# A change to a kernel

A Trainium2 kernel in raw Bass. Each change is traced through the code before it is run; then its result is given, and at the end why.

## The inputs

From the reference program:

~~~python
D_MODEL = 2048
BATCH = 1
SEQ = 256
DEPTH = 1
N_MIXERS = 4
GROUP_WIDTH = D_MODEL // N_MIXERS
N_HEADS_GLA = 4
N_HEADS_GDN = 4
N_POOL_GROUPS = 4
N_HEADS_FOX = 4
HEAD_DIM = GROUP_WIDTH // 4
GLA_KEY_DIM = HEAD_DIM // 2
GLA_GATE_RANK = 16
GLA_GATE_TAU = 16.0
GDN_CONV = 4
POOL_WINDOWS = (2, 4, 8, 16)
POOL_GROUP_DIM = GROUP_WIDTH // N_POOL_GROUPS
CHUNK = 64
FOX_BLOCK = 128
D_FF = 256 * int(math.ceil(8 * D_MODEL / 3 / 256))
FFN_CONV = 3
EPS = 1e-6
IN_SPLITS = (
    N_HEADS_GLA * GLA_KEY_DIM,
    N_HEADS_GLA * GLA_KEY_DIM,
    GROUP_WIDTH,
    GROUP_WIDTH,
    GLA_GATE_RANK,
    3 * GROUP_WIDTH,
    GROUP_WIDTH,
    N_HEADS_GDN,
    N_HEADS_GDN,
    GROUP_WIDTH,
    GROUP_WIDTH,
    GROUP_WIDTH,
    GROUP_WIDTH,
    N_HEADS_FOX,
)
IN_WIDTH = sum(IN_SPLITS)
SPLIT_IDX = tuple(sum(IN_SPLITS[:i + 1]) for i in range(len(IN_SPLITS) - 1))
HEAD_DIM_2 = 64
NSA_HEADS = 16
NSA_KV_HEADS = 2
NSA_HPG = NSA_HEADS // NSA_KV_HEADS
NEG = -1e30
def setup_inputs(seed=0):
    out = dict(first_inputs(seed))
    for name, value in second_inputs(seed + 1).items():
        if name != "x":
            out[name + "_2"] = value
    return out
def setup_inputs(seed=0):
    import zlib
    import numpy as np
    out = dict(_drawn_inputs(seed))
    spreads = {}
    factors = {'gla_w_lr': 3.4,
     'gla_b_lr': 8.0,
     'gla_norm': 4.491,
     'gdn_a_log': 6.163,
     'gdn_norm': 5.134,
     'pool_scale': 3.726,
     'fox_f_bias': 116.848,
     'ffn_conv_b': 8.0,
     'attn_norm_2': 7.218,
     'cmp_pos_k_2': 8.0,
     'sinks_2': 38.136,
     'ffn_norm_2': 41.7,
     'final_norm_2': 22.082,
     'cmp_pos_v_2': 8.0}
    for name, (base, spread) in spreads.items():
        noise = np.random.default_rng([zlib.crc32(name.encode()), seed]).standard_normal(out[name].shape)
        drawn = base * np.exp(spread * noise) if base else spread * noise
        out[name] = jnp.asarray(drawn.astype(out[name].dtype))
    for name, factor in factors.items():
        out[name] = (out[name] * factor).astype(out[name].dtype)
    return out
~~~

## The kernel

This version passes the check below. Parts that the changes do not touch are left out, as marked.

~~~python
from contextlib import ExitStack
import concourse.bass as bass
import numpy as np
from concourse import mybir
ALU = mybir.AluOpType
ACT = mybir.ActivationFunctionType
F32 = mybir.dt.float32
I32 = mybir.dt.int32
U32 = mybir.dt.uint32
X_AXIS = mybir.AxisListType.X
P = 128
T = 256
NT = T // P
D = 2048
KT = D // P
NB = 512
SLOTS = 4
KS = KT // SLOTS
HD = 128
DK = 64
CH = 64
# ... lines 22 to 34 left out
BLK = {}
_b = 0
for _n, _c in (("in1", 12), ("out1", 4), ("up", 22), ("down", 22), ("in2", 7), ("out2", 8), ("wq", 4)):
    BLK[_n] = _b
# ... lines 39 to 45 left out
VEC = {
# ... lines 47 to 54 left out
def tables():
# ... lines 56 to 58 left out
    cols = {}
# ... lines 60 to 69 left out
    row, col = i[:, None] % CH, np.arange(CH)[None, :]
# ... lines 71 to 95 left out
    at, off = {}, 0
    for name, c in cols.items():
        at[name] = (off, c.shape[1])
        off += c.shape[1]
    return at, np.concatenate([np.asarray(c, np.float32) for c in cols.values()], axis=1)
TAB_AT, TAB = tables()
# ... lines 102 to 114 stand in the diff
}
STEPS |= {f"load{s}": ((f"mod_slot{s}", 12 * 2 * 16), (f"row{s}", 0)) for s in range(4)}
STEPS |= {f"reuse{s}": ((name, n), (f"free{s}", 0)) for s, (name, n) in enumerate((
    ("pair_diff", 4), ("pair_exp", 4), ("pair_q", 4), ("pair_used", 4), ("inv_off", 5), ("inv_x", 10), ("inv_x_out", 10), ("inv_delta", 10)))}
STEPS |= {"reuse8": (("inv_new", 10), ("weights", 0))}
# ... lines 120 to 122 left out
        self.eng, self.at, self.own, self.n, self.turn = eng, at, own, {}, None
    def __call__(self, ins, name=None, wait=True):
# ... lines 125 to 131 left out
        self.per, self.turn, self.before = per, i, dict(self.n)
# ... lines 133 to 138 left out
def build(nc, a, out, scratch, shifted):
    ctx = ExitStack()
    sb = lambda n, s, d=F32: ctx.enter_context(nc.sbuf_tensor(n, s, d))
    sems = {}
    def sem(name):
        name = STEP_OF[name][0] if name in STEP_OF else name
        if name not in sems:
            sems[name] = ctx.enter_context(nc.semaphore(name))
        return sems[name]
    def at(name, n):
        return sem(name), n + STEP_OF[name][1] if name in STEP_OF else n
    tab = sb("tab", [P, TAB.shape[1]])
    tb = lambda name, w=None: tab[:, TAB_AT[name][0]:TAB_AT[name][0] + (w or TAB_AT[name][1])]
    ident = tb("ident")
# ... lines 153 to 155 left out
    vc = lambda name, k=0, n=1: vcols[:, VEC[name][0], VEC[name][1] + k:VEC[name][1] + k + n]
    small = sb("small", [P, 4 + 4 + 4 + 16])
    x = sb("x", [P, NT, D])
    ring = sb("ring", [P, SLOTS, KS, NB])
    hT = sb("hT", [P, KT, T])
    yT = sb("yT", [P, KT, T])
    xs = yT[:].rearrange("p k t -> p (k t)").rearrange("p (t d) -> p t d", t=NT)
# ... lines 163 to 166 left out
    stat = sb("stat", [P, 32])
    arena = sb("arena", [P, 12800])
    ps = ctx.enter_context(nc.psum_tensor("ps", [P, 8, NB], F32))
# ... lines 170 to 207 left out
    TURNS = [(FOX_Q, P, 2, "act"), (FOX_Q + 256, P, 2, "act"), (FOX_K, P, 2, "vec"), (FOX_K + 256, P, 2, "vec"),
# ... lines 209 to 229 left out
    DOWN_BANK = ({"P1": 4, "P2": 2, "P3": 0, "P4": 6, "P5": 5, "P6": 3, "P7": 1}, {"P1": 7, "P2": 4, "P3": 2, "P4": 3, "P5": 1, "P6": 5, "P7": 0})
    down_slot = lambda step: at(f"slot{step % SLOTS}", 16 * BLK["down"] + 32 * (step // SLOTS + 1))
    down_used = lambda steps: at("unit_used", DOWN_BASE + 2 * steps)
    PARTS = 7
# ... lines 234 to 245 left out
    PAIRS_K = KS // 2
# ... lines 247 to 254 left out
    up_p1 = vrows[:].rearrange("p a b -> p (a b)").rearrange("p (m n) -> p m n", m=2)
    up_slot_used = lambda q: at("unit_used", UP_BASE + q)
    up_in = lambda q: at(f"slot{q % SLOTS}", 16 * (BLK["up"] + q // SLOTS + 1))
    OUT2_HALF = KT // 2
    OUT2_STEPS = 2 * OUT2_HALF
    OUT2_BASE = SLOTS * BLK["out2"]
    OUT2_BANK = ({"P1": 0, "P2": 3, "P3": 4, "P4": 6, "P5": 1, "P6": 5, "P7": 2}, {"P1": 7, "P2": 0, "P3": 3, "P4": 5, "P5": 2, "P6": 1, "P7": 4})
    out2_slot = lambda step: at(f"slot{step % SLOTS}", 16 * BLK["out2"] + 32 * (step // SLOTS + 1))
    out2_used = lambda steps: at("unit_used", OUT2_BASE + 2 * steps)
    out2_t = lambda step, n: at("out2_sums", 4 * step + n + (1 if step >= 2 else 0) + (PARTS if step > OUT2_HALF else 0))
    out2_part = lambda half, n: at("out2_sums", 1 + 4 * (OUT2_HALF + 1 if half == 0 else OUT2_STEPS) + PARTS * half + n)
# ... lines 266 to 272 stand in the diff
    UNITS = [(t, br) for t in range(NT) for br in BRANCHES]
    NU = len(UNITS)
    at_unit = lambda i, past, u: i * NU + (past * NU + u)
    kv_head = lambda past, u: (past + u // NU) // 4
# ... lines 277 to 280 left out
    in2_cols = lambda pos: slice(NB * IN2[pos], min(NB * IN2[pos] + NB, W2))
# ... lines 282 to 291 left out
    HEADS, TOP = 8, 16
    PICKS = HEADS * TOP
    SIDES = 2 * HEADS
    peer = carve(arena[:], {"q": (2, 2, T), "score": (HEADS, 2, P), "sum": (1, TOP * TOP), "hot": (TOP, TOP), "val": (2, TOP), "at_f": (2, TOP),
                            "hi_f": (1, TOP), "lo_f": (1, TOP), "e1": (1, TOP), "e2": (1, TOP)})
    later = gates[:, 0, :].rearrange("p (c n) -> p c n", n=P)
# ... lines 298 to 301 left out
    EARLY = 4
# ... lines 303 to 313 left out
    wq_first = [near_rows[q].rearrange("p (k n) -> p k n", n=NB) for q in range(SLOTS)]
# ... lines 315 to 322 left out
    def _(sp):
# ... lines 324 to 326 left out
        def slot_load(view, u, s, first, cols, w, turn=0):
            if not first:
                sp.wait_ge(*at("unit_used", turn + (u + s - SLOTS + 1)))
            sp.dma_start(ring[:, s, :, 0:w], view[:, KS * s:KS * (s + 1), cols]).then_inc(sem(f"slot{s}"), 16)
# ... lines 331 to 350 left out
        def first_load(q, b):
            if q:
                sp.wait_ge(*at("unit_used", SLOTS * (q - 1) + b + 1))
            sp.dma_start(ring[:, b, :, 0:FIRST], w1v["w_in"][:, KS * q:KS * (q + 1), FIRST * b:FIRST * (b + 1)]).then_inc(sem(f"slot{b}"), 16)
        def in2_loads(first, end):
            for b in range(first, end):
                w = min(NB, W2 - NB * IN2[b])
                for q in range(SLOTS):
                    if b:
                        slot_load(w1v["w_in_2"], (BLK["in2"] + b) * SLOTS, q, False, in2_cols(b), w)
                    else:
                        sp.wait_ge(*down_used(DOWN_STEPS - SLOTS + q + 1))
                        sp.dma_start(ring[:, q, :, 0:w], w1v["w_in_2"][:, KS * IN2_ORDER[q]:KS * (IN2_ORDER[q] + 1), in2_cols(b)]).then_inc(sem(f"slot{q}"), 16)
# ... lines 364 to 375 left out
        sp.wait_ge(*at("unit_used", SLOTS * BLK["out1"]))
        load("mixer_w_in", w_lr, a["gla_w_lr"])
        load("mixer_w_in", pool["pw"], a["pool_w"].rearrange("g c d -> c g d"))
        def out1_load(u):
            b, part = OUT1[u]
            if u >= SLOTS:
                sp.wait_ge(*at("unit_used", SLOTS * BLK["out1"] + u - SLOTS + 1))
            sp.dma_start(ring[:, u % SLOTS, :, :], w1v["w_out"][:, KS * part:KS * (part + 1), NB * b:NB * (b + 1)]).then_inc(sem(f"slot{u % SLOTS}"), 16)
# ... lines 384 to 387 left out
        for half in range(2):
# ... lines 389 to 400 left out
        for step in range(DOWN_STEPS):
# ... lines 402 to 422 left out
        for step in range(OUT2_STEPS):
# ... lines 424 to 451 left out
    def _(pool_eng):
        def mod_load(cols, j):
            pool_eng.dma_start(mod["ring"][:, j % 4], w_mod[:, 2 * j:2 * j + 2, cols]).then_inc(sem(f"mod_slot{j % 4}"), 16)
# ... lines 455 to 502 left out
        def scaled(i, past, u):
# ... lines 504 to 536 left out
    def _(act):
        link = Chain(act, at, "act_chain")
# ... lines 539 to 541 left out
        def norm(n, scaled=True, summed=False):
            for t in range(0 if summed else NT):
                act.activation(xs[:, t], x[:, t], ACT.Square, accum_out=stat[:, t:t + 1]).then_inc(sem("squares"), 1)
            act.wait_ge(*at("mean_sq", n + 1))
            act.activation(stat[:, 4:6], stat[:, 2:4], ACT.Sqrt).then_inc(sem("root"), 1)
            if not scaled:
                return
            act.wait_ge(*at("squares", 2 * n + 2))
            act.wait_ge(*at("rstd", n + 1))
            act.activation(xs[:, 1], x[:, 1], ACT.Copy, scale=stat[:, 7:8]).then_inc(sem("xs_act"), 1)
# ... lines 552 to 558 left out
                ins.then_inc(sem("hT_act"), 1)
        def raw_cols(n, g, bank, scale, quarter=None):
            act.wait_ge(*at("hT_turned", 16 + 4 * (n - 2) + g + 1))
            for k in range(KS):
                f = KS * (g if quarter is None else quarter) + k
                ins = act.activation(hT[:, f, :], ps[:, bank + k // 2, T * (k % 2):T * (k % 2 + 1)], ACT.Copy, scale=scale[:, f:f + 1])
            ins.then_inc(sem("hT_act"), 1)
# ... lines 566 to 594 left out
            ins.then_inc(sem("hT_act"), 1)
# ... lines 596 to 616 left out
        for h in range(4):
            for t in range(NT):
                part = fox["logit"][:, h, (0, P)[t]:(P, 3 * P)[t]]
# ... lines 620 to 722 left out
        def residual_evac(blk, ev):
            for i in range(4):
                if i:
                    act.wait_ge(*at("added", i))
# ... lines 727 to 729 left out
                act.wait_ge(*at("unit_used", SLOTS * blk + OUT1_LAST[i][1]))
                act.copy(ffn["y"][:, 0, :], ps[:, OUT1_BANK(i), :]).then_inc(sem("evac_act"), 1)
        act.wait_ge(*at("mix_out", 4))
        residual_evac(BLK["out1"], EVB["out1"])
        act.wait_ge(*at("x_done", 1))
        part_square(3).then_inc(sem("squares"), 2)
        norm(1, summed=True)
        norm_cols(1, mod_col[:, 48:64], mod_col[:, 32:48])
        act.wait_ge(*at("ffn_credit", 1))
        def first_product(i, m):
            act.wait_ge(*at("unit_used", i * 8 + SLOTS * (BLK["up"] + m + 1)))
            act.copy(up_p1[:, m], up_ps(m, UP_PLACE["P1"], 1)).then_inc(sem("up_p1"), 1)
        def conv_group(i):
            first_product(i, 0)
            act.wait_ge(*at("gate_free", i + 2))
            act.wait_ge(*at("act_out", i + 1))
# ... lines 746 to 750 left out
            if i is LAST_GROUP:
                for q in range(2, 4):
                    act.wait_ge(*at("gate_sum", q + 1))
                    act.copy(gate_pairs[:, q], ps[:, 2 * q - 4:2 * q - 2, :]).then_inc(sem("gate_out"), 1)
# ... lines 755 to 759 left out
        for half in range(2):
            act.wait_ge(*down_used(HALF_K * (half + 1)))
            act.copy(corner[:, 0], ps[:, DOWN_BANK[half]["P1"], :]).then_inc(sem("down_p1"), 1)
        for g in range(4):
            raw_cols(2, g, IN2_TURN[g], vc("attn_norm", 0, 16), IN2_ORDER[g])
        act.wait_ge(*at("x_done", 5))
        norm(2, scaled=False)
        act.wait_ge(*at("x_done", 6))
        norm(3, scaled=False)
        act.wait_ge(*at("xs_vec", 3))
        def in2_evac(pos):
            act.wait_ge(*at("unit_used", SLOTS * (BLK["in2"] + pos + 1)))
            cols = in2_cols(pos)
            act.activation(p2[:, 0, cols], ps[:, 2 * (pos % 2), 0:cols.stop - cols.start], ACT.Copy, scale=stat[:, 8:9]).then_inc(sem("evac_act"), 1)
# ... lines 774 to 786 left out
        def softmax_exp(i, past, u):
# ... lines 788 to 792 left out
            for h in range(2):
                ins = act.activation(hyb["p"][:, u % 4, h, 0:n], ps[:, u % 4, T * h:T * h + n], ACT.Exp, bias=hst["least"][:, u % NU, h:h + 1], scale=-1.0,
                                     accum_out=hst["sum"][:, u % NU, h:h + 1])
# ... lines 796 to 801 left out
        def turned_out(i, past, u, more):
# ... lines 803 to 809 left out
            act.copy(hyb["pT"][0:r, u % 2, 0:n, :], ps[0:r, 4 + u % 2, 0:P * n].rearrange("p (a b) -> p a b", b=P)).then_inc(sem("att_pT"), 1)
# ... lines 811 to 818 left out
        def attended(i, past, k, u):
            act.wait_ge(*at("att_pv", at_unit(i, past, u + 2)))
            act.copy(yT[:, bass.ds(i + (past + 8 * k), 1), :], ps[:, 6 + k, 0:T].unsqueeze(1)).then_inc(sem("att_out"), 1)
# ... lines 822 to 829 left out
        with act.Fori(0, 6) as i:
            head_pair(i, 1)
        head_pair(0, 7, False)
        for k in range(2):
# ... lines 834 to 850 stand in the diff
                act.wait_ge(*at("x_done", 8 + 2 * t + half))
# ... lines 852 to 872 stand in the diff
        best_exp(1)
        for g in range(GS):
            act.wait_ge(*at("h_done", g + 1))
            h = peer["h"][:, 0, TOP * g:TOP * (g + 1)]
            act.activation(h, h, ACT.Gelu_apprx_tanh).then_inc(sem("h_gelu"), 1)
            act.wait_ge(*at("weights", g + 1))
            if g:
                act.wait_ge(*v_added(g - 1))
            for j, r in enumerate(by_pe(g)):
                act.activation(diag[:, j, :], ident, ACT.Copy, scale=peer["weight"][:, 0, TOP * g + r:TOP * g + r + 1]).then_inc(sem("diag_out"), 1)
            if g == HEADS + 1:
# ... lines 884 to 891 left out
    def _(pe):
        pe.wait_ge(*at("tab_in", 32))
        pe.matmul(ps[0:32, 6, 0:384], rel[:], tb("bucket")[0:32, :], start=True, stop=True).then_inc(sem("bias_rows_ps"), 1)
        flat_acc = mod["acc"].rearrange("p a b -> p (a b)")
        def mod_sums(used, first, n, dst, fresh):
# ... lines 897 to 899 left out
            ins.then_inc(sem("mod_sum"), 1)
        def norm_turn(n):
            pe.wait_ge(*at("xs_vec", n + 1))
            pe.wait_ge(*at("xs_act", n + 1))
            for g in range(8):
                if g >= 4:
                    pe.wait_ge(sem("hT_vec" if g % 2 else "hT_act"), n * 4 + (g - 4) // 2 + 1)
# ... lines 907 to 911 left out
            pe.wait_ge(*at("hT_act", n * 4 + 4))
            pe.wait_ge(*at("hT_vec", n * 4 + 4))
        def raw_turn(n, g, bank):
            for k in range(KS):
                for t in range(NT):
                    f = KS * g + k
                    ins = pe.transpose(ps[:, bank + k // 2, T * (k % 2) + P * t:T * (k % 2) + P * (t + 1)], x[:, t, P * f:P * (f + 1)], ident)
            ins.then_inc(sem("hT_turned"), 1)
        def project(lhs, blk, ev, n, tail, by_vec=True, begin=None, order=range(SLOTS)):
            def one(i, step, b, w, between=None):
# ... lines 922 to 924 left out
                for s in range(SLOTS):
# ... lines 926 to 932 left out
                    ins.then_inc(sem("unit_used"), 1)
# ... lines 934 to 959 left out
        ins.then_inc(sem("vec_T"), 1)
# ... lines 961 to 963 left out
        for q in range(SLOTS):
            mod_sums((q + 1) * MOD_UNITS, 8 * q, 8, ps[:, 7, FIRST + 8 * q:FIRST + 8 * q + 8], q == 0)
            pe.wait_ge(*at("hT_act", q + 1))
            pe.wait_ge(*at("hT_vec", q + 1))
            for b in range(SLOTS):
# ... lines 969 to 973 left out
                ins.then_inc(sem("unit_used"), 1)
        project(hT, BLK["in1"] + SLOTS, EVB["in1"] + SLOTS, 7, W1 - SLOTS * FIRST - 7 * NB, by_vec=False)
        def turn(g, banks=4):
            col, w, tiles, _ = TURNS[g]
# ... lines 978 to 1000 left out
        for h in range(4):
            bank = (4, 7)[h % 2]
# ... lines 1003 to 1007 left out
        def fox_values(h):
            bank = (4, 7)[h % 2]
# ... lines 1010 to 1044 left out
        def out1_unit(u, bank, start=False, stop=False):
# ... lines 1046 to 1050 left out
            ins.then_inc(sem("unit_used"), 1)
# ... lines 1052 to 1061 left out
                    ins.then_inc(sem("unit_used"), 1)
# ... lines 1063 to 1138 left out
            ins.then_inc(sem("gate_sum"), 1)
# ... lines 1140 to 1144 left out
        ins.then_inc(sem("qk_sum"), 1)
# ... lines 1146 to 1156 left out
        ins.then_inc(sem("gdn_rows"), 1)
# ... lines 1158 to 1164 left out
        ins.then_inc(sem("gdn_kk"), 1)
# ... lines 1166 to 1168 left out
        ins.then_inc(sem("k_turned"), 1)
        for n in range(8):
            ins = pe.transpose(ps[:, 2 + n // 4, P * (n % 4):P * (n % 4 + 1)], gdn["conv"][:, 8 + n % 4, tok(n)], ident)
        ins.then_inc(sem("v_turned"), 1)
# ... lines 1173 to 1175 left out
        ins.then_inc(sem("inv_turned"), 1)
# ... lines 1177 to 1274 left out
                    product("P3", summed("S4", 4), h(1, 1)).then_inc(sem("unit_used"), 1)
# ... lines 1276 to 1281 left out
                ins.then_inc(sem("gate_sum"), 1)
# ... lines 1283 to 1287 left out
        def down_step(step):
            half, k = divmod(step, HALF_K)
            bank, b, t = DOWN_BANK[half], ring[:, step % SLOTS], t_of[:, step % 2]
# ... lines 1291 to 1330 left out
            ins.then_inc(sem("unit_used"), 2)
        for step in range(DOWN_STEPS):
# ... lines 1333 to 1389 left out
        def score(i, past, u):
# ... lines 1391 to 1463 left out
        def out2_step(step):
            half, k = divmod(step, OUT2_HALF)
            bank, b, t = OUT2_BANK[half], ring[:, step % SLOTS], out2["t"][:, step % 2]
# ... lines 1467 to 1469 left out
            def p4():
                pe.wait_ge(*out2_t(step, 4))
                if first:
                    pe.wait_ge(*out2_part(0, 2))
# ... lines 1474 to 1485 left out
            if first:
                pe.wait_ge(*out2_part(0, 1))
# ... lines 1488 to 1491 left out
            if first:
                pe.wait_ge(*out2_part(0, 3))
            product("P5", out2["s1"][:, k, :], t[:, 0, :])
            pe.wait_ge(*out2_t(step, 2))
            if first:
                pe.wait_ge(*out2_part(0, 5))
            product("P7", out2["s3"][:, k, :], t[:, 2, :])
            pe.wait_ge(*out2_t(step, 3))
            if first:
                pe.wait_ge(*out2_part(0, 6))
            ins = product("P6", out2["s2"][:, k, :], t[:, 1, :])
# ... lines 1503 to 1568 stand in the diff
                pe.wait_ge(*at("diag_out", DIAGS[g] + j + 1))
                pe.wait_ge(*row_in(n))
                for b in range(4):
                    ins = pe.matmul(ps[:, 4 * t + b, :], diag[:, j, :], row_slots[n % ROWS][:, NB * b:NB * (b + 1)],
                                    start=(h == 0 and j == 0), stop=(h == HEADS - 1 and r == by_pe(g)[-1]))
                ins.then_inc(sem(f"free{n % ROWS}"), 1)
            if EARLY + g < HEADS:
                ask_head(EARLY + g, False)
    @block.vector
    def _(vec):
        link = Chain(vec, at, "vec_chain")
        vec.memset(stat[:, 14:15], 0.0).then_inc(sem("evac_vec"), 2 + EVB["out1"])
        vec.memset(stat[:, 15:16], 0.0).then_inc(sem("evac_act"), 2)
        vec.memset(stat[:, 30:31], EPS).then_inc(sem("eps_in"), 1)
        def norm_mean(n):
            vec.wait_ge(*at("squares", 2 * n + 2))
            vec.tensor_scalar(stat[:, 2:4], stat[:, 0:2], 1.0 / D, EPS, ALU.mult, ALU.add).then_inc(sem("mean_sq"), 1)
        def norm(n, scaled=True):
            if n == 1:
                vec.wait_ge(*at("squares", 4))
                link(vec.tensor_reduce(stat[:, 0:2], part_sq.rearrange("p (t i) -> p t i", t=NT), X_AXIS, ALU.add))
            if n:
                norm_mean(n)
            vec.wait_ge(*at("root", n + 1))
            vec.reciprocal(stat[:, 6:8], stat[:, 4:6]).then_inc(sem("rstd"), 1)
            vec.wait_ge(*at("rstd", n + 1))
            if scaled:
                vec.tensor_scalar(xs[:, 0], x[:, 0], stat[:, 6:7], None, ALU.mult).then_inc(sem("xs_vec"), 1)
        def norm_cols(n, scale, shift):
            for g in range(1, 8, 2):
                vec.wait_ge(*at("hT_turned", n * 8 + g + 1))
                for k in range(2):
                    f = 2 * g + k
                    bank = ps[:, g % 4, T * k:T * (k + 1)]
# ... lines 1603 to 1607 left out
        def evac(blk, n, dst, tail, scale):
            def one(turn, cols, b, w):
                vec.wait_ge(*at("unit_used", turn + SLOTS * (blk + b + 1)))
                vec.tensor_scalar(dst[:, 1, cols], ps[:, 2 * (b % 2) + 1, 0:w], scale, None, ALU.mult).then_inc(sem("evac_vec"), 1)
# ... lines 1612 to 1621 left out
        def mod_unit(block, j, to, fresh, ring_of, turn=0):
# ... lines 1623 to 1636 left out
        def mod_finish(n, cols, sums, bias, weight):
            vec.wait_ge(*at("mod_sum", n))
            link(vec.tensor_tensor(cols, sums, bias, ALU.add))
            link(vec.scalar_tensor_tensor(out=cols[:, 1], in0=cols[:, 1], scalar=1.0, in1=weight, op0=ALU.add, op1=ALU.mult), "mod_cols")
        two = lambda v: v.rearrange("p (g k) -> p g k", g=2)
        for q in range(SLOTS):
# ... lines 1643 to 1649 left out
            if q == 0:
                vec.wait_ge(*at("vcols", 2))
                vec.memset(ps[:, 7, FIRST:NB], 0.0).then_inc(sem("sums_zero"), 1)
                vec.wait_ge(*at("bias_rows_ps", 1))
# ... lines 1654 to 1671 left out
        link(vec.scalar_tensor_tensor(out=fox["e"], in0=fox["z"], scalar=-1.0, in1=fox["z"], op0=ALU.mult, op1=ALU.max), "abs_z")
# ... lines 1673 to 1678 left out
        link(vec.scalar_tensor_tensor(out=fox["z"], in0=fox["z"], scalar=0.0, in1=fox["l"], op0=ALU.min, op1=ALU.subtract), "fox_lf")
# ... lines 1680 to 1689 left out
        for h in range(4):
            bank = (4, 7)[h % 2]
# ... lines 1692 to 1720 left out
        link(vec.scalar_tensor_tensor(out=gla["e"], in0=gla["z"], scalar=-1.0, in1=gla["z"], op0=ALU.mult, op1=ALU.max), "abs_z")
        vec.wait_ge(*at("ln_z", 2))
        link(vec.scalar_tensor_tensor(out=gla["z"], in0=gla["z"], scalar=0.0, in1=gla["e"], op0=ALU.min, op1=ALU.subtract))
# ... lines 1724 to 1756 left out
        link(vec.scalar_tensor_tensor(out=scale2, in0=scale2, scalar=1.0, in1=vc("norm_ffn", 0, KT), op0=ALU.add, op1=ALU.mult), "mod_cols")
# ... lines 1758 to 1800 left out
        def head_norm(m, sq, gate, norm, y0):
            vec.wait_ge(*at("o_root", m + 1))
            for j in range(2):
                y, two = yT[:, y0 + j:y0 + j + 3:2, :], lambda v: v.rearrange("p (h t) -> p h t", h=2)
# ... lines 1805 to 1814 left out
        link(vec.scalar_tensor_tensor(out=gdn["e"], in0=gdn["z"], scalar=-1.0, in1=gdn["z"], op0=ALU.mult, op1=ALU.max), "abs_z")
# ... lines 1816 to 1824 left out
        link(vec.scalar_tensor_tensor(out=gdn["z"], in0=gdn["z"], scalar=0.0, in1=gdn["g"], op0=ALU.max, op1=ALU.add))
        vec.wait_ge(*at("gdn_alog", 1))
        link(vec.scalar_tensor_tensor(out=by_tile(gsm("g")), in0=by_tile(gsm("z")), scalar=-1.0,
                                      in1=gdn["decay"].to_broadcast([P, NT, 4]), op0=ALU.mult, op1=ALU.mult), "gdn_g")
# ... lines 1829 to 1848 left out
        link(vec.scalar_tensor_tensor(out=q4, in0=q4, scalar=HD ** -0.5, in1=gdn["sq"][:, 0:4, :], op0=ALU.mult, op1=ALU.mult), "qk_norm")
# ... lines 1850 to 1933 left out
                link(vec.tensor_tensor(x[:, 0, r], x[:, 0, r], y, ALU.add), "added")
# ... lines 1935 to 1948 left out
        def token_sums(q):
# ... lines 1950 to 1952 left out
            to = lambda n: h_of[n][:, PAIRS_K * q:PAIRS_K * (q + 1), :]
# ... lines 1954 to 1965 left out
        vec.memset(stat[:, 25:26], 0.0).then_inc(sem("act_out"), 1)
        two_f = lambda v: v.rearrange("p (f t) -> p f t", f=2)
        four_f = lambda v: v.rearrange("p (f t) -> p f t", f=4)
        def product_sums(n):
# ... lines 1970 to 1973 left out
            vec.tensor_tensor(raw[:, 0:2, 0:P], p1, two_f(up_ps(m, UP_PLACE["P2"], 1)), ALU.add)
            link(vec.tensor_tensor(raw[:, 2:4, 0:P], p1, two_f(up_ps(m, UP_PLACE["P6"], 1)), ALU.add))
            twice_u2 = raw[:, 2:4, 0:P].unsqueeze(1).to_broadcast([P, 2, 2, P])
            to = raw[:, :, P:T].rearrange("p (h f) t -> p h f t", h=2)
            link(vec.tensor_tensor(to, twice_u2, four_f(up_ps(m, UP_PLACE["P5"], 2)).rearrange("p (h f) t -> p h f t", h=2), ALU.add))
            link(vec.tensor_tensor(raw[:, 2:4, 0:P], raw[:, 2:4, P:T], two_f(up_ps(m, UP_PLACE["P4"], 1)), ALU.subtract))
            link(vec.tensor_tensor(raw[:, :, P:T], raw[:, :, P:T], four_f(up_ps(m, UP_PLACE["P3"], 2)), ALU.add), ("gate_free", "up_free")[m], wait=False)
# ... lines 1981 to 2035 left out
        def parts(half):
            bank = DOWN_BANK[half]
# ... lines 2038 to 2056 left out
                link(vec.tensor_tensor(xr, xr, pair, ALU.add), "x_done")
        right_sums(0)
        right_sums(1)
        for step in range(2, DOWN_STEPS):
# ... lines 2061 to 2070 left out
        norm(2, scaled=False)
# ... lines 2072 to 2077 left out
        norm(3, scaled=False)
# ... lines 2079 to 2180 left out
        def out2_left(lo, hi, name=None):
# ... lines 2182 to 2186 left out
            link(vec.tensor_tensor(s2, s1, a11, ALU.subtract))
            link(vec.tensor_tensor(s4, a12, s2, ALU.subtract), name)
        corner2 = out2["corner"]
        def out2_part_sum(half, to, left, name, op=ALU.add):
            link(vec.tensor_tensor(corner2[:, to], corner2[:, left], ps[:, OUT2_BANK[half][name], :], op), "out2_sums")
        def out2_ready(half):
            vec.wait_ge(*out2_used(OUT2_HALF * (half + 1)))
            vec.wait_ge(*at("out2_p1", half + 1))
        def out2_first_parts():
            out2_ready(0)
            for to, left, name, op in ((1, 0, "P2", ALU.add), (0, 0, "P6", ALU.add), (3, 0, "P7", ALU.add), (2, 0, "P5", ALU.add), (2, 2, "P3", ALU.add), (4, 3, "P5", ALU.add), (3, 3, "P4", ALU.subtract)):
                out2_part_sum(0, to, left, name, op)
# ... lines 2199 to 2208 stand in the diff
        out2_left(0, 2, "out2_sums")
        out2_left(2, OUT2_HALF)
        for step in range(2, OUT2_STEPS):
            if step == OUT2_HALF + 1:
                out2_first_parts()
            out2_right(step)
            if step == 4:
                vec.wait_ge(*at("keys_turned", 1))
                link(vec.tensor_copy(peer["keysT"], ps[:, 7, 0:2 * P].rearrange("p (s n) -> p s n", s=2)), "keys_out")
# ... lines 2218 to 2231 stand in the diff
                for c in range(n):
                    ins = vec.max(out=values(c)[:, r], in_=scores(c))
                link(ins)
                for c in range(n):
                    ins = vec.max_index(out=places(c)[:, r], in_max=values(c)[:, r], in_values=scores(c))
# ... lines 2237 to 2241 left out
        def choose_sides(g):
            t, h = g // HEADS, g % HEADS
            vec.wait_ge(*at("later_out" if t else "score_out", h + 1))
# ... lines 2245 to 2262 left out
            link(vec.tensor_tensor(peer["weight"][:, 0, TOP * g:TOP * (g + 1)], best, best[:, 0:1].to_broadcast([P, TOP]), ALU.subtract), "best_shift")
        def dot_row(g, r):
# ... lines 2265 to 2267 left out
            vec.tensor_tensor_reduce(slot, slot, xs[:, g // HEADS], 1.0, 0.0, ALU.mult, ALU.add, peer["h16"][:, 0, r:r + 1]).then_inc(sem(f"free{n % ROWS}"), 1)
        def dots_done(g):
            vec.wait_ge(*row_free(U_ROW(g, TOP - 1)))
# ... lines 2271 to 2274 left out
            link(vec.scalar_tensor_tensor(out=x[:, t], in0=row_slots[n % ROWS], scalar=peer["weight"][:, 0, TOP * g + r:TOP * g + r + 1], in1=x[:, t],
                                          op0=ALU.mult, op1=ALU.add))
            vec.sem_inc(sem(f"free{n % ROWS}"), 1)
        def weigh(g):
            total = peer["total"][:, 0, g:g + 1]
            w = peer["weight"][:, 0, TOP * g:TOP * (g + 1)]
            vec.wait_ge(*at("best_exp", g + 1))
# ... lines 2282 to 2284 left out
        def join(t):
            vec.wait_ge(*v_added(HEADS * (t + 1) - 1))
            for half in range(2):
                cols = slice(D // 2 * half, D // 2 * (half + 1))
                link(vec.tensor_tensor(x[:, t, cols], x[:, t, cols], ps[:, 4 * t + 2 * half:4 * t + 2 * half + 2, :].rearrange("p a b -> p (a b)"), ALU.add), "x_done")
        def last_mean(t):
            vec.wait_ge(*at("squares", 12 + 2 * t))
            vec.tensor_tensor(stat[:, 2 + t:3 + t], stat[:, 2 + t:3 + t], stat[:, t:t + 1], ALU.add).then_inc(sem("mean_sq"), 1)
        def last_norm(t):
            vec.wait_ge(*at("norm_in", 48))
            vec.wait_ge(*at("root", 6 + t))
            link(vec.reciprocal(stat[:, 6 + t:7 + t], stat[:, 4 + t:5 + t]))
            for half in range(2):
                cols = slice(D // 2 * half, D // 2 * (half + 1))
                link(vec.scalar_tensor_tensor(out=x[:, t, cols], in0=x[:, t, cols], scalar=stat[:, 6 + t:7 + t], in1=out_gain[:, cols], op0=ALU.mult, op1=ALU.mult), "out_row")
        for s in range(3):
# ... lines 2301 to 2306 stand in the diff
        link(ins)
        vec.sem_inc(sem("free7"), 1)
        vec.wait_ge(*at("unit_used", SLOTS * (BLK["wq"] + 1)))
        for s in range(3, 7):
# ... lines 2311 to 2368 left out
~~~

## The check

Each version is built for the chip and then run in the instruction-level simulator with its race detector on. The run must end, and the outputs must be finite and agree with the reference within bounds. A version can fail by a data race, a semaphore race, a deadlock, NaN or inf, wrong values, a read of memory that it has not written, or a refusal by the build. The simulator fills memory that was never written with NaN and refuses most reads of bytes that still belong to an earlier tile.

## Change 1, to the kernel above

~~~diff
--- before.py
+++ after.py
@@ -102,13 +102,13 @@
 STEPS = {
     "fox_vec": (("fox_lf", 1), ("fox_cum_out", 1), ("fox_logit", 4), ("fox_max", 1), ("fox_p", 2), ("w_sums", 0)),
     "gla_vec": (("gla_z_out", 1), ("gla_b", 1), ("gla_kd", 1), ("gla_ke", 1), ("gate_conv", 0)),
-    "gla_act": (("gla_eb", 1), ("gla_ekd", 1), ("gla_gate", 1), ("up_p1", 0)),
-    "gdn_pe": (("qk_sum", 1), ("gdn_cum", 1), ("gdn_rows", 1), ("gdn_kk", 1), ("k_turned", 1), ("v_turned", 1), ("inv_turned", 1)),
+    "gla_act": (("gla_eb", 1), ("gla_ekd", 1), ("gla_gate", 1), ("up_p1", 2 * 11), ("wq_cols", 0)),
+    "gdn_pe": (("qk_sum", 1), ("gdn_cum", 1), ("gdn_rows", 1), ("gdn_kk", 1), ("k_turned", 1), ("v_turned", 1), ("inv_turned", 1), ("wq_first", 0)),
     "gdn_act": (("gdn_alog", 1), ("conv0", 1), ("conv_silu", 1), ("qk_sq", 1), ("gdn_gate", 1), ("gdn_beta", 1), ("qk_ln", 1), ("qk_root", 1), ("gdn_ecum", 1),
                 ("gdn_erows", 1), ("gdn_dT", 1), ("gdn_fac", 1), ("k_scaled", 1), ("inv_out", 1)),
     "gdn_vec": (("gdn_g", 1), ("conv_sum", 1), ("out1_part0", 1), ("gdn_cum_out", 1), ("out1_part1", 1), ("qk_norm", 2), ("gdn_rows_out", 1), ("kb_out", 2),
-                ("gdn_diff", 1), ("gdn_bg", 1), ("attn_out", 1), ("h_sums", 16), ("act_out", 0)),
-    "start_pe": (("bias_rows_ps", 1), ("vec_T", 1), ("mod_sum", 6), ("gate_sum", 4)),
+                ("gdn_diff", 1), ("gdn_bg", 1), ("attn_out", 1), ("h_sums", 16), ("act_out", 1 + 11), ("x0_done", 0)),
+    "start_pe": (("bias_rows_ps", 1), ("vec_T", 1), ("mod_sum", 6), ("gate_sum", 4), ("wq_turned", 0)),
     "late_loads": (("cmp_w_in", 16 * 6), ("wq_in", 0)),
     "start_act": (("cond", 1), ("vcols", 2), ("gate_out", 4), ("down_p1", 2), ("out2_p1", 2)),
     "seven_vec": (("down_sums", 1 + 4 * 44 + 14), ("out2_sums", 0)),
@@ -266,7 +266,9 @@
     y_of = lambda k, t: yT[:, k, P * t:P * (t + 1)]
     out2 = carve(arena[:], {"t": (2, 4, NB), "s1": (OUT2_HALF, P), "s2": (OUT2_HALF, P), "s3": (OUT2_HALF, P), "s4": (OUT2_HALF, P), "corner": (5, NB)})
     WQ_ORDER = (0, 2, 1, 3)
-    WQ_TURN = (6, 0, 6, 0)
+    WQ_TURN = ((6, 6, 7, 0), (1, 2, 3, 0))
+    WQ_FIRST = ((0, 0), (1, 0), (0, 1), (1, 1))
+    WQ_FIRST_BANK = (6, 7, 4, 5)
     IN2_ORDER = (0, 2, 1, 3)
     IN2_TURN = (6, 4, 2, 6)
     BRANCHES = ("slc", "win", "cmp", "ban")
@@ -834,17 +836,25 @@
             attended(0, 7, k, NU - 2 + k)
         act.wait_ge(*at("att_out", 17))
         act.dma_start(peer["keys"], a["peer_subkeys_2"].rearrange("s n d -> n s d")).then_inc(sem("keys_in"), 16)
-        for half in range(2):
+        def wq_cols(t, i):
+            act.wait_ge(*at("wq_turned", 4 * t + i + 1))
+            for k in range(KS):
+                f = KS * WQ_ORDER[i] + k
+                ins = act.activation(hT[:, f, P * t:P * (t + 1)], ps[:, WQ_TURN[t][i], P * k:P * (k + 1)], ACT.Copy, scale=vc("ffn_norm2", f))
+            ins.then_inc(sem("wq_cols"), 1)
+        def out2_first_product(half):
             act.wait_ge(*out2_used(OUT2_HALF * (half + 1)))
             act.copy(out2["corner"][:, 0], ps[:, OUT2_BANK[half]["P1"], :]).then_inc(sem("out2_p1"), 1)
-        for g in range(4):
-            raw_cols(3, g, WQ_TURN[g], vc("ffn_norm2", 0, 16), WQ_ORDER[g])
-        act.wait_ge(*at("x_done", 7))
-        norm(4, scaled=False)
+        out2_first_product(0)
+        wq_cols(0, 0)
+        wq_cols(0, 1)
+        out2_first_product(1)
+        wq_cols(0, 2)
+        wq_cols(0, 3)
         def best_exp(g):
             act.wait_ge(*at("best_shift", g + 1))
-            w = peer["weight"][:, 0, TOP * g:TOP * (g + 1)]
-            act.activation(w, w, ACT.Exp, accum_out=peer["total"][:, 0, g:g + 1]).then_inc(sem("best_exp"), 1)
+            t, w = g // HEADS, peer["weight"][:, 0, TOP * g:TOP * (g + 1)]
+            act.activation(w, w, ACT.Exp, scale=stat[:, 6 + t:7 + t], accum_out=peer["total"][:, 0, g:g + 1]).then_inc(sem("best_exp"), 1)
         def last_norm(t):
             for half in range(2):
                 cols = slice(D // 2 * half, D // 2 * (half + 1))
@@ -852,21 +862,38 @@
                 act.activation(xs[:, t, cols], x[:, t, cols], ACT.Square, accum_out=stat[:, 2 * half + t:2 * half + t + 1]).then_inc(sem("squares"), 1)
             act.wait_ge(*at("mean_sq", 6 + t))
             act.activation(stat[:, 4 + t:5 + t], stat[:, 2 + t:3 + t], ACT.Sqrt, scale=1.0 / D, bias=stat[:, 30:31]).then_inc(sem("root"), 1)
+        def take_first(i):
+            (h, t), bank = WQ_FIRST[i], WQ_FIRST_BANK[i]
+            two = lambda cols: ps[:, bank, cols].rearrange("p (s n) -> p s n", s=2)
+            act.wait_ge(*(at("wq_first", i + 1) if i < 3 else at("unit_used", SLOTS * (BLK["wq"] + 1))))
+            act.copy(peer["q"][:, h, :, P * t:P * (t + 1)], two(slice(0, T))).then_inc(sem("wq_out"), 1)
+            act.wait_ge(*at("keys_scored", i + 1))
+            act.copy(later[:, 2 * h:2 * h + 2, :] if t else peer["score"][:, h], two(slice(T, 2 * T))).then_inc(sem("later_out" if t else "score_out"), 1)
         def take_head(h):
             if h % 2:
                 act.wait_ge(*at("unit_used", SLOTS * (BLK["wq"] + h // 2 + 1)))
             else:
-                act.wait_ge(*at("wq_even", h // 2 + 1))
+                act.wait_ge(*at("wq_even", h // 2))
             pair = 4 + 2 * (h % 2)
             act.copy(peer["q"][:, h % 2], ps[:, pair:pair + 2, 0:T]).then_inc(sem("wq_out"), 1)
-            act.wait_ge(*at("keys_scored", h + 1))
-            if h == 0:
-                act.wait_ge(*at("rstd", 5))
+            act.wait_ge(*at("keys_scored", h + 3))
             scored = ps[:, pair:pair + 2, T:2 * T].rearrange("p t (s n) -> p t s n", s=2)
-            act.activation(peer["score"][:, h], scored[:, 0], ACT.Copy, scale=stat[:, 6:7]).then_inc(sem("score_out"), 1)
-            act.activation(later[:, 2 * h:2 * h + 2, :], scored[:, 1], ACT.Copy, scale=stat[:, 7:8]).then_inc(sem("later_out"), 1)
-        take_head(0)
-        take_head(1)
+            act.copy(peer["score"][:, h], scored[:, 0]).then_inc(sem("score_out"), 1)
+            act.copy(later[:, 2 * h:2 * h + 2, :], scored[:, 1]).then_inc(sem("later_out"), 1)
+        take_first(0)
+        wq_cols(1, 0)
+        wq_cols(1, 1)
+        for t in range(NT):
+            act.wait_ge(*(at("x_done", 7) if t else at("x0_done", 2)))
+            act.activation(xs[:, t], x[:, t], ACT.Square, accum_out=stat[:, t:t + 1]).then_inc(sem("squares"), 1)
+        wq_cols(1, 2)
+        wq_cols(1, 3)
+        take_first(1)
+        act.wait_ge(*at("mean_sq", 5))
+        act.activation(stat[:, 4:6], stat[:, 2:4], ACT.Sqrt).then_inc(sem("root"), 1)
+        take_first(2)
+        take_first(3)
+        act.wait_ge(*at("rstd", 5))
         best_exp(0)
         for h in range(2, EARLY):
             take_head(h)
@@ -1503,66 +1530,107 @@
             if not first:
                 ins = p4()
             ins.then_inc(sem("unit_used"), 2)
+        def wq_turn(t, i):
+            for k in range(KS):
+                f = KS * WQ_ORDER[i] + k
+                ins = pe.transpose(ps[:, WQ_TURN[t][i], P * k:P * (k + 1)], x[:, t, P * f:P * (f + 1)], ident)
+            ins.then_inc(sem("wq_turned"), 1)
         for step in range(OUT2_STEPS):
             if step == 2:
                 pe.wait_ge(*at("keys_in", 16))
                 for side in range(2):
                     ins = pe.transpose(ps[:, 7, P * side:P * (side + 1)], peer["keys"][:, side, :], ident)
                 ins.then_inc(sem("keys_turned"), 1)
+            if step == 12:
+                pe.wait_ge(*at("added", 5))
+                pe.wait_ge(*out2_part(0, PARTS))
+                wq_turn(0, 0)
+            if step == 14:
+                pe.wait_ge(*at("wq_cols", 1))
+                wq_turn(0, 1)
             out2_step(step)
-        pe.wait_ge(*at("added", 6))
-        pe.wait_ge(*out2_part(0, PARTS))
+        def ask_first(i, s):
+            (h, t), bank = WQ_FIRST[i], WQ_FIRST_BANK[i]
+            pe.wait_ge(*at("wq_cols", 4 * t + (s + 1 if t or s else 2)))
+            for k in range(KS):
+                for f in range(2):
+                    col = P * (2 * h + f)
+                    ins = pe.matmul(ps[:, bank, P * f:P * (f + 1)], wq_first[s][:, k, col:col + P], hT[:, KS * WQ_ORDER[s] + k, P * t:P * (t + 1)],
+                                    start=(s == k == f == 0), stop=(s == SLOTS - 1 and k == KS - 1), skip_group_check=True)
+            if i == len(WQ_FIRST) - 1:
+                ins.then_inc(sem("unit_used"), 1)
+            elif s == SLOTS - 1:
+                ins.then_inc(sem("wq_first"), 1)
+        def score_first(i):
+            (h, t), bank = WQ_FIRST[i], WQ_FIRST_BANK[i]
+            pe.wait_ge(*at("wq_out", i + 1))
+            for side in range(2):
+                ins = pe.matmul(ps[:, bank, T + P * side:T + P * (side + 1)], peer["q"][:, h, side, P * t:P * (t + 1)], peer["keysT"][:, side, :], start=True, stop=True)
+            ins.then_inc(sem("keys_scored"), 1)
+        pe.wait_ge(*at("wq_in", 16 * SLOTS))
+        ask_first(0, 0)
+        pe.wait_ge(*at("x0_done", 1))
         pe.wait_ge(*at("out2_p1", 2))
-        raw_turn(3, WQ_ORDER[0], WQ_TURN[0])
-        pe.wait_ge(*out2_part(1, 2))
-        raw_turn(3, WQ_ORDER[1], WQ_TURN[1])
-        pe.wait_ge(*out2_part(1, 4))
+        wq_turn(0, 2)
+        ask_first(0, 1)
+        pe.wait_ge(*at("x0_done", 2))
+        pe.wait_ge(*out2_part(1, 1))
+        wq_turn(0, 3)
+        ask_first(0, 2)
+        ask_first(0, 3)
+        pe.wait_ge(*out2_part(1, PARTS))
+        wq_turn(1, 0)
+        wq_turn(1, 1)
+        score_first(0)
+        for s in range(SLOTS):
+            ask_first(1, s)
+        pe.wait_ge(*at("x_done", 7))
+        wq_turn(1, 2)
+        wq_turn(1, 3)
+        score_first(1)
+        for s in range(SLOTS):
+            ask_first(2, s)
+        ask_first(3, 0)
+        score_first(2)
+        for s in range(1, SLOTS):
+            ask_first(3, s)
         def score_head(h):
-            pe.wait_ge(*at("wq_out", h + 1))
+            pe.wait_ge(*at("wq_out", h + 3))
             for t in range(NT):
                 for side in range(2):
                     ins = pe.matmul(ps[:, 4 + 2 * (h % 2) + t, T + P * side:T + P * (side + 1)], peer["q"][:, h % 2, side, P * t:P * (t + 1)], peer["keysT"][:, side, :],
                                     start=True, stop=True)
             ins.then_inc(sem("keys_scored"), 1)
         def ask_head(h, more):
-            if h == 1:
-                pe.wait_ge(*at("hT_act", 16))
-                score_head(0)
-            if h >= 2:
-                pe.wait_ge(*at("wq_out", h - 1))
+            if h == 2:
+                pe.wait_ge(*at("later_out", 1))
+                score_first(3)
+                pe.wait_ge(*at("later_out", 2))
+            else:
+                pe.wait_ge(*at("wq_out", h + 1))
                 pe.wait_ge(*at("later_out", h - 1))
             for s in range(SLOTS):
-                if h == 0:
-                    if s in (1, 2):
-                        pe.wait_ge(*at("added", 6 + s))
-                        pe.wait_ge(*at("hT_act", 12 + s))
-                        raw_turn(3, WQ_ORDER[1 + s], WQ_TURN[1 + s])
-                    pe.wait_ge(*at("hT_act", 12 + s + 1))
-                quarter = WQ_ORDER[s] if h < 2 else s
-                if h == 0 and s == 0:
-                    pe.wait_ge(*at("wq_in", 16 * SLOTS))
-                if h % 2 == 0 and h:
+                if h % 2 == 0:
                     pe.wait_ge(*at(f"slot{s}", 16 * (BLK["wq"] + h // 2)))
-                weights = wq_first[s] if h < 2 else ring[:, s]
                 for k in range(KS):
                     for f in range(2):
                         col = P * (2 * (h % 2) + f)
-                        ins = pe.matmul(ps[:, 4 + 2 * (h % 2) + f, 0:T], weights[:, k, col:col + P], hT[:, KS * quarter + k, :],
+                        ins = pe.matmul(ps[:, 4 + 2 * (h % 2) + f, 0:T], ring[:, s, k, col:col + P], hT[:, KS * s + k, :],
                                         start=(s == 0 and k == 0), stop=(s == SLOTS - 1 and k == KS - 1))
                 if h % 2:
                     ins.then_inc(sem("unit_used"), 1)
                 elif s == SLOTS - 1:
                     ins.then_inc(sem("wq_even"), 1)
-                if s == 0 and 1 < h < EARLY:
+                if s == 0 and h == 3:
                     score_head(h - 1)
             if not more:
                 score_head(h)
-        for h in range(EARLY):
+        for h in range(2, EARLY):
             ask_head(h, h + 1 < EARLY)
         for g in range(GS):
             t, h = g // HEADS, g % HEADS
             if g == HEADS:
-                pe.wait_ge(*at("wq_out", HEADS))
+                pe.wait_ge(*at("wq_out", HEADS + 2))
                 pe.wait_ge(*at("later_out", HEADS))
             for j, r in enumerate(by_pe(g)):
                 n = V_ROW(g, r)
@@ -2199,10 +2267,9 @@
         def out2_add(t):
             xr = pairs(x[:, t, :], 0)
             link(vec.tensor_tensor(xr, xr, corner2[:, 1 + 2 * t:3 + 2 * t, :], ALU.add), "added")
-        def out2_block(c, upper, lower):
+        def out2_tile(t, c, part, name=None):
             r = slice(NB * c, NB * (c + 1))
-            link(vec.tensor_tensor(x[:, 0, r], x[:, 0, r], corner2[:, upper], ALU.add))
-            link(vec.tensor_tensor(x[:, 1, r], x[:, 1, r], corner2[:, lower], ALU.add), "added")
+            link(vec.tensor_tensor(x[:, t, r], x[:, t, r], corner2[:, part], ALU.add), name)
         out2_right(0)
         out2_right(1)
         vec.wait_ge(*at("att_out", 17))
@@ -2218,14 +2285,15 @@
             if OUT2_HALF < step <= OUT2_HALF + 2:
                 out2_add(step - OUT2_HALF - 1)
         out2_ready(1)
-        for to, left, name, op in ((1, 0, "P2", ALU.add), (0, 0, "P6", ALU.add), (3, 0, "P7", ALU.add), (4, 3, "P4", ALU.subtract)):
+        out2_part_sum(1, 1, 0, "P2")
+        out2_tile(0, 1, 1, "x0_done")
+        for to, left, name, op in ((0, 0, "P6", ALU.add), (2, 0, "P5", ALU.add), (2, 2, "P3", ALU.add)):
             out2_part_sum(1, to, left, name, op)
-        out2_block(1, 1, 4)
-        for to, left, name, op in ((2, 0, "P5", ALU.add), (3, 3, "P5", ALU.add), (2, 2, "P3", ALU.add)):
+        out2_tile(0, 3, 2, "x0_done")
+        for to, left, name, op in ((3, 0, "P7", ALU.add), (4, 3, "P4", ALU.subtract), (3, 3, "P5", ALU.add)):
             out2_part_sum(1, to, left, name, op)
-        out2_block(3, 2, 3)
-        link(vec.memset(stat[:, 22:23], 0.0), "x_done")
-        norm(4, scaled=False)
+        out2_tile(1, 1, 4)
+        out2_tile(1, 3, 3, "x_done")
         def top16(n, scores, values, places):
             for half in range(2):
                 r = slice(8 * half, 8 * half + 8)
@@ -2301,6 +2369,7 @@
             vec.sem_inc(sem(f"free{s}"), 1)
         choose_sides(0)
         choose_sums(0)
+        norm(4, scaled=False)
         vec.wait_ge(*at("norm_in", 32))
         for t in range(NT):
             ins = vec.scalar_tensor_tensor(out=xs[:, t], in0=x[:, t], scalar=stat[:, 6 + t:7 + t], in1=ask_gain, op0=ALU.mult, op1=ALU.mult)
~~~

### Trace

1. Hunks in order.
- STEPS: `up_p1` gets 22 with `wq_cols` behind it; `wq_first` follows `inv_turned`; `act_out` gets 12 with `x0_done` behind it; `wq_turned` follows `gate_sum`.
- Constants: `WQ_TURN` per tile, `WQ_FIRST`, `WQ_FIRST_BANK` (6, 7, 4, 5).
- ACT: `wq_cols` replaces `raw_cols(3, ...)` into `hT`. The squares are opened out. `take_first` serves heads 0 and 1 per tile. Scores are copied unscaled, and `best_exp` takes `scale=stat[:, 6+t:7+t]`.
- PE: `wq_turn` at steps 12 and 14 and after the loop; `ask_first`, `score_first`; `ask_head` starts at 2.
- DVE: `out2_tile`, a new order of the second half's sums, the `x_done` memset removed, `norm(4)` after `choose_sums(0)`.

2. Semaphore offsets. Are merged names raised by one engine in sequence? `wq_cols` and `up_p1` are both ACT. BLK["up"] is 22, which is 11 groups with m in 0..1, so 22 increments. `act_out` gets one from the memset and one per group; the group's increment stands in lines left out. `gate_sum` 4 agrees with ACT's `at("gate_sum", q + 1)` up to q=3 and with `gate_out` 4. `inv_turned` shows one increment at top indent. `wq_even` is in no STEPS entry, so one fewer increment shifts nothing else. Visible counts agree.

3. DVE values. The half's sums run: corner1 = c0+P2, tile 0 block 1 gets corner1; c0 += P6; corner2 = c0+P5, then +P3, tile 0 block 3 gets corner2; corner3 = c0+P7; corner4 = corner3-P4; corner3 += P5; tile 1 blocks 1 and 3 get 4 and 3. The old order gave blocks (1: 1,4) and (3: 2,3) from the same terms, and P2 still reads corner0 before P6. There are 7 sums, so `out2_part(1, PARTS)` is reached. `x_done` still receives its seventh increment; no printed wait asks for `added` above 6.

4. First turns. At step 12 PE waits `added` 5 (`out2_add(0)`, issued at DVE step 9) and `out2_part(0, 7)` = 1+36+7 = 44. It reads x tile 0, quarter 0, and writes bank 6. Half 1 uses banks 7,0,3,5,2,1,4, so 6 is free, and half 0's P4 there has been read. Step 14 reuses bank 6 after `wq_cols` 1. Quarters 0 and 2 are what `out2_add` finished: the old code turned these two after `added` 6 alone. `out2_add(1)` touches only tile 1.

5. Could the early write of `hT` hit a live reader? The out2 products read `yT`, `arena` and `ring`; attention finished before DVE passed `att_out` 17. No printed out2 access reads `hT`.

6. Later turns. `wq_turn(0,2)`, bank 7, waits `out2_p1` 2, and P1 of half 1 was in bank 7. `wq_turn(0,3)`, bank 0, waits `out2_part(1,1)`, the read of P2 in bank 0. Their x blocks come with `x0_done` 1 and 2. Tile 1 uses banks 1, 2, 3 after all seven sums, and bank 0 after `wq_cols` 4, waited in `ask_first(0,3)`. `added` 6 precedes those sums in the DVE chain; `x_done` 7 covers quarters 1 and 3. No bank has PE writing while another engine reads.

7. `ask_first`. i=0, s=0 waits `wq_cols` 2, so bank 6 has been read twice and quarter 0 is written; s=1,2,3 wait 2,3,4. For t=1 the waits are 5..8. Bank 7 for i=1 was freed at `wq_cols` 3; banks 4 and 5 (P7, P4) by the seventh sum.

8. Do two column groups in one bank spoil each other? Only s=k=f=0 has `start`. It clears the bits of the whole bank; f=1's first matmul then finds clear bits and overwrites, and the rest accumulate. This is the first idiom in the Trainium skill's PSUM page. Turns between s=0 and s=1 go to banks 7 and 0. `score_first` starts in columns T.. only after `wq_out`, when the queries have been copied out; its second start clears bits but not side 0's data.

9. Handshakes. `wq_out` and `keys_scored` count 1..4 for the first four, then head h is h+3, as `take_head`, `score_head` and `HEADS + 2` have it. `score_out` gets heads 0,1 from i=0,1; `later_out` gets them from i=2,3. `take_head(2)` waits `wq_even` 1. `unit_used` gets 4 from i=3, as head 1 gave. `ask_head(2)` takes banks 4,5 after `later_out` 2, which is i=3's last read; `ask_head(3)` takes 6,7 after `wq_out` 4 and `later_out` 2, past i=0,1. h=4 needs `wq_out` 5 and `later_out` 3, both from `take_head(2)`.

10. Deadlock? PE: turns (0,0), (0,1), ask 0, turns (1,0), (1,1), score 0, ask 1, turns (1,2), (1,3), score 1, ask 2, ask (3,0), score 2, the rest of ask 3. ACT: cols 1..4, take 0, cols 5,6, squares, cols 7,8, take 1, `mean_sq` 5, root, take 2, take 3, `rstd` 5, `best_exp(0)`. `mean_sq` 5 needs DVE past `choose_sides(0)`, which needs `score_out` 1 from take 0. `best_exp(0)` needs `best_shift` 1 and `rstd` 5, both without any later ACT work. PE's score 2 waits take 2, which needs only root's inputs. No cycle. `wq_in` is waited before `wq_turn(0,2)`; its issue lines are left out, but DVE's `x_done` needs none of the turns from `wq_turn(0,2)` on.

11. Aliases. `peer["q"]` is arena 0..1024 and `score` 1024..3072, over `out2["t"]` 0..4096. ACT writes q after `wq_first` 1, behind every out2 product on PE. Corner starts at 8192, clear of these. `xs` is `yT`: the squares start after `x0_done` 2, behind `out2_ready(1)`, so PE has finished with y. DVE's later `xs` writes follow root 5. The q halves are rewritten by heads 2 and 3 after ACT waited `keys_scored` 4.

12. Does moving `norm(4)` free row slots 0..2 too early? The `free{s}` increments now follow the last `out2_tile` link rather than root. All out2 readers on PE and ACT lie behind `out2_ready(1)`, and the link's default wait covers DVE's own corner reads; `link(ins)` before `free7` relies on the same form. The slot map is left out. Slots 3..6 still wait for `unit_used` 4 of wq, raised by the last `ask_first(3)`, the last reader of `wq_first`.

13. Arithmetic and operands. rstd is positive and common to a token, so the top-16 choices are unchanged; exp(rstd·(best − best0)) restores the weights. The scale is a [P,1] fp32 pointer, which ACTIVATE takes alongside an accumulator output. `stat[:, 6]` is rewritten only after root 6, behind tile 0's exps on ACT. Shapes in `take_first` are [P,2,128] on both sides. ACT copies read PSUM, which is allowed.

14. Weighing. The riskiest new access is the packed query group with transposes running before out2 ends. `pe.wait_ge(*out2_part(0, PARTS))`, the `wq_cols` waits and the single `start` close it. What remains rests on left-out counts behind the new offsets and the slot map. The forecast is a pass.

Verdict before the run: it passes the check (chance of passing: 80 in 100).

### Result

The version passed the check. It also gave the right result on a Trainium2 chip.

## Why change 1 passed

A near version failed with a data race:

~~~text
PsumBankConflict: PSUM bank conflict (core 0): PE WRITE(ps) and the earlier Activation READ(ps) both use PSUM bank 6, partitions 0-31, and nothing orders them: the earlier instruction is Activation instruction #550 and engine PE is only synchronized with Activation instructions through #546.
Prior Instruction I-3712 : ACT Activation out=[dt.float32@hT_set+2816:[[4096, 128], [1, 128]]] in=[dt.float32@ps_set+3456:[[4096, 128], [1, 128]], 0, dt.float32@vcols_set+59:[[512, 128], [1, 1]], 0] func=ActivationFunctionType.Copy  update:S[gla_act]++1
[cut]
~~~

From that version to this one:

~~~diff
--- before.py
+++ after.py
@@ -866,5 +866,5 @@
             (h, t), bank = WQ_FIRST[i], WQ_FIRST_BANK[i]
             two = lambda cols: ps[:, bank, cols].rearrange("p (s n) -> p s n", s=2)
-            act.wait_ge(*at("wq_first", i + 1))
+            act.wait_ge(*(at("wq_first", i + 1) if i < 3 else at("unit_used", SLOTS * (BLK["wq"] + 1))))
             act.copy(peer["q"][:, h, :, P * t:P * (t + 1)], two(slice(0, T))).then_inc(sem("wq_out"), 1)
             act.wait_ge(*at("keys_scored", i + 1))
@@ -1552,5 +1552,5 @@
         def ask_first(i, s):
             (h, t), bank = WQ_FIRST[i], WQ_FIRST_BANK[i]
-            pe.wait_ge(*at("wq_cols", 4 * t + s + 1))
+            pe.wait_ge(*at("wq_cols", 4 * t + (s + 1 if t or s else 2)))
             for k in range(KS):
                 for f in range(2):
~~~

It could most easily have broken at bank 6. `WQ_TURN` puts both of tile 0's first turns there, and `WQ_FIRST_BANK` puts the first query group there too. `ask_first(0, 0)` may therefore write only after ACT has read bank 6 for the second turn. The passing version waits `4 * t + (s + 1 if t or s else 2)`, which is `wq_cols` 2 for i=0, s=0.

The near version waited `4 * t + s + 1`, which is 1. Its message names an ACT read at ps+3456, which is 384 elements into bank 6, so k=3. The output is hT+2816, which is f=11, t=0: `KS * WQ_ORDER[1] + 3`. That is the last copy of `wq_cols(0, 1)`. PE was ordered only through #546, four copies earlier, the end of `wq_cols(0, 0)`. The PE write is likely the first matmul of `ask_first(0, 0)`; the message does not name the line.

`wq_turn(0, 1)` cannot be that write, since ACT reads its result afterwards. The rule comes from the message and the Trainium skill's PSUM page: two engines must be ordered on a shared bank and quadrant, whatever the bytes.

The trace in hindsight. The forecast was right. Step 7 decided it: `wq_cols` 2 means bank 6 has been read twice.

Step 2 is false in "BLK["up"] is 22". The number 22 is the block count in the tuple ("up", 22); `BLK["up"]` holds the running start `_b`, 16 if the left-out line adds each count. The 22 increments still hold.

Step 4 is false in "after `added` 6 alone". The old code also waited `out2_part(0, PARTS)` and `out2_p1` 2, and `out2_part(1, 2)` before the second turn.

Step 8 is false in "Turns between s=0 and s=1 go to banks 7 and 0". Only `wq_turn(0, 2)`, bank 7, stands between them; `wq_turn(0, 3)`, bank 0, stands between s=1 and s=2. Neither touches bank 6, so the conclusion holds.

Step 10 leaves turns (0,2) and (0,3), which stand inside ask 0, out of its PE list. It is also false in that take 2 "needs only root's inputs": take 2 also waits `wq_first` 3, which ask 2 raises before score 2, so there is still no cycle.

Steps 2, 4, 12 and 13 rested partly on left-out lines: the per-group increments, the earlier `added` counts and `pairs`, the slot map, and the order of tile 0's exps. The pass settles these for the simulator, and the chip result was right too.

To carry over. When a PSUM bank takes several transposes in turn and then a matmul group, count the evacuations of that bank and check that the group's first write waits for the last one. A per-quarter index that only proves the operand is ready can be one short.
